# Transformer trunk: two feed-forward blocks around a gated two-branch attention mixer

A Trainium2 kernel in Tile, and a series of changes to it. Each change is traced through the code, then its result is given.

The kernel runs a feed-forward block, an input projection, two attention branches with gates, an output projection, a second feed-forward block and a final norm over 1024 tokens. The large products are Strassen style: `products` walks a list `seq` of seven products per group, and `Down` does the same for projections back to the residual; every operand is split into a high and a low part, and `mm3` issues three matmuls per bank. After each entry of `seq`, `run` calls `after` (here `store_z`, which writes projected channels to `z_d`, `zs_d` or `g_d`) and then `at_end` with a count that falls to 0, at which `hooks` start rotary, value and key preparation. Residual tiles live in `fx` and `fa`, right operands in the `ar` tiles, and short-lived data in small tag rings such as `xs` (2 slots) and `raw` (4). The framework orders accesses to each tile by the order in which the code writes them, and a new tile of a tag waits until an older one is released.

## The kernel

This version passes the check below. Parts that the changes do not touch are left out, as marked.

~~~python
from contextlib import ExitStack
import numpy as np
import concourse.bass as bass
import concourse.tile as tile
from concourse import mybir
from concourse.masks import make_identity
from concourse._compat import with_exitstack
F32 = mybir.dt.float32
F32R = mybir.dt.float32r
AF = mybir.ActivationFunctionType
ALU = mybir.AluOpType
P = 128
T = 1024
D = 1024
NC8 = D // P
NTT = T // P
FF = 2816
NF = FF // P
HD = 64
GW = 64
ROWS = T // GW
NEG = -1.0e30
BIG = 1.0e38
EPS = 1e-6
QA, KA, VA, QB, KVB, GA, GB = 0, 512, 1024, 1536, 2048, 2304, 3328
def f32v(ap):
    return ap.bitcast(F32)
@with_exitstack
def trunk_kernel(ctx, tc, x, xt, n1, wg1, wu1, wd1, nm, win, rpb, sink, wa, wb, wo,
# ... lines 30 to 33 left out
    const = ctx.enter_context(tc.tile_pool(name="const", bufs=1))
    main = ctx.enter_context(tc.tile_pool(name="main", bufs=1))
    ps = ctx.enter_context(tc.tile_pool(name="ps", bufs=4, space=bass.MemoryType.PSUM))
    dram = ctx.enter_context(tc.tile_pool(name="dram", bufs=1, space=bass.MemoryType.DRAM))
    uid = [0]
    def nm_(s):
        uid[0] += 1
        return f"{s}_{uid[0]}"
    ident = const.tile([P, P], F32, name="ident")
    make_identity(nc, ident)
    nhalf4 = const.tile([P, 4], F32, name="nhalf")
# ... lines 45 to 47 left out
    fa = main.tile([P, 4096], F32, name="fa")
    fx = {}
    def new_fx(k, dt=F32):
        fx[k] = main.tile([P, 1024], dt, tag=f"fx{k}", bufs=1, name=nm_("fx"))
        return fx[k]
    def new_ar(g, dt=F32R):
        ar[g] = main.tile([P, 4, 1024], dt, tag=f"ar{g}", bufs=1, name=nm_("ar"))
        return ar[g]
    def slot(k):
        return ar[k // 4][:, k % 4, :]
    def bank(tag):
        return ps.tile([P, 512], F32, tag=tag, name=nm_(tag))
    def raw4():
        return main.tile([P, 1024], F32, tag="raw", bufs=4, name=nm_("raw"))
    def xs4():
        return main.tile([P, 1024], F32, tag="xs", bufs=2, name=nm_("xs"))
    def ws4():
        return main.tile([P, 1024], F32R, tag="ws", bufs=8, name=nm_("ws"))
    def split(dst_hi, dst_lo, src, eng=None):
        nc.scalar.copy(dst_hi, src)
        (eng or nc.vector).tensor_tensor(dst_lo, src, f32v(dst_hi), op=ALU.subtract)
    def load_split(h, l, src_ap, a, b, r=None, eng=None):
        n = a * b
        r = raw4() if r is None else r
        nc.sync.dma_start(r[:, :n].rearrange("p (a b) -> p a b", a=a), src_ap)
        split(h[:, :n], l[:, :n], r[:, :n], eng)
        return (h[:, :n].rearrange("p (a b) -> p a b", a=a), l[:, :n].rearrange("p (a b) -> p a b", a=a))
    def w_cols(w, c0, n=P):
        return w[:, c0:c0 + n].rearrange("(c p) f -> p c f", p=P)
    def load_w(w, c0, r=None, eng=None):
        return load_split(ws4(), ws4(), w_cols(w, c0), w.shape[0] // P, P, r, eng)
    def load_gain(g):
        gb = const.tile([P, 1152], F32, tag="gain", bufs=1, name=nm_("gain"))
        nc.sync.dma_start(gb[:, :D], g.partition_broadcast(P))
        return gb[:, :D]
    def normed(h, gb, xs=None, parts=1):
        xs = xs4() if xs is None else xs
        w = D // parts
        cols = [slice(i * w, (i + 1) * w) for i in range(parts)]
        st = const.tile([P, 4], F32, tag="st", bufs=4, name=nm_("st"))
        for i, c in enumerate(cols):
            nc.scalar.activation(xs[:, c], h[:, c], AF.Square, scale=D ** -0.5, accum_out=st[:, i:i + 1])
        if parts == 2:
            nc.gpsimd.tensor_tensor(st[:, 0:1], st[:, 0:1], st[:, 1:2], op=ALU.add)
        nc.gpsimd.tensor_scalar(st[:, 0:1], st[:, 0:1], EPS, None, op0=ALU.add)
        nc.gpsimd.tensor_tensor(st[:, 2:3], st[:, 0:1], nhalf, op=ALU.pow)
        for c in cols:
            nc.vector.scalar_tensor_tensor(out=xs[:, c], in0=h[:, c], scalar=st[:, 2:3], in1=gb[:, c],
                                           op0=ALU.mult, op1=ALU.mult)
        return xs
    def turned(xs):
        pts = []
        for half in range(2):
            pt = bank("d")
            for c in range(4):
                nc.tensor.transpose(pt[:, c * P:(c + 1) * P], xs[:, (half * 4 + c) * P:(half * 4 + c + 1) * P], ident)
            pts.append(pt.rearrange("p (c t) -> p c t", c=4))
        return pts
    def mm3(banks, first, last, lhs, rhs, **kw):
        for b, r in zip(banks, rhs):
            nc.tensor.matmul(b, lhs[0], r[0], start=first, stop=False, **kw)
        for b, r in zip(banks, rhs):
            nc.tensor.matmul(b, lhs[0], r[1], start=False, stop=False, **kw)
        for b, r in zip(banks, rhs):
            nc.tensor.matmul(b, lhs[1], r[0], start=False, stop=last, **kw)
    def drain(gen, n=1 << 30):
        for _ in range(n):
            if next(gen, gen) is gen:
                return
    def res(t):
        return fx[t] if t < 4 else fa[:, (t - 4) * 1024:(t - 3) * 1024]
    def transition(pre, gain, turn_tile, post, halves=1):
        h, xs = {}, {}
        n = NTT // halves
        for base in range(0, NTT, n):
            for t in (base, base + 1):
                h[t] = pre(t)
            xs[base] = normed(h.pop(base), gain)
            yield
            for t in range(base, base + n):
                if t + 2 < base + n:
                    h[t + 2] = pre(t + 2)
                if t + 1 < base + n:
                    xs[t + 1] = normed(h.pop(t + 1), gain)
                turn_tile(t, xs.pop(t))
                if t:
                    post(t - 1)
                yield
        post(NTT - 1)
    B11, B21, T2, T1, B22, T3, T4 = range(7)
    def rhs(o):
        return [ar[o][:, k:k + 2, :].rearrange("p a (b t) -> p (a b) t", b=2) for k in (0, 2)]
    kept = []
    def to_strassen(t, xs):
        pa, pb = turned(xs)
        tt = t % 4
        cols = slice(tt * P, (tt + 1) * P)
        def put(o, src, eng=None):
            h, l = rhs(o)
            split(h[:, :, cols], l[:, :, cols], src, eng)
        x11 = res(tt)[:, :512].rearrange("p (c t) -> p c t", c=4)
        x21 = res(tt)[:, 512:].rearrange("p (c t) -> p c t", c=4)
        if t < 4:
            put(B11, pa)
            put(B21, pb)
            nc.scalar.copy(x11, pa)
            nc.scalar.copy(x21, pb)
            return
        t1 = res(t)[:, :512].rearrange("p (c t) -> p c t", c=4)
# ... lines 157 to 164 left out
        if kept:
            x12 = main.tile([P, 512], F32, tag="s1", bufs=1, name=nm_("s1"))
            nc.scalar.copy(x12.rearrange("p (c t) -> p c t", c=4), pa)
            nc.sync.dma_start(kept[0][t - 4], x12)
    def strassen_rest():
        for o, k in ((T3, 0), (T4, 512)):
            h, l = rhs(o)
            for tt in range(4):
                cols = slice(tt * P, (tt + 1) * P)
                split(h[:, :, cols], l[:, :, cols], res(tt)[:, k:k + 512].rearrange("p (c t) -> p c t", c=4))
    NP = NF // 2
    PRODUCTS = ("P1", "P2", "P5", "P6", "P7", "P3", "P4")
    RIGHT = dict(P1=B11, P2=B21, P6=T2, P5=T1, P7=T3, P3=B22, P4=T4)
    def products(src, n, after, at_end, extra, ring, by_hand=False):
        seq = [(i, p, m) for i in range(n) for p in PRODUCTS for m in range(2)]
        early = [(i, p, m) for i in (range(2, 5) if by_hand else range(3)) for p in ("P1", "P2") for m in range(2)]
        if by_hand:
            early = [(i, p, m) for p in ("P2", "P1") for i in range(2) for m in range(2)] + early
        shared = (2, 3, 4) if by_hand else (2,)
        seq = early + [s for s in seq if s not in early]
        raws, ahead, lhs, snap, bks = {}, {}, {}, [{} for _ in range(n)], [{} for _ in range(n)]
        nraw, nsn = [0], [0]
        def raw_slot():
            r = nraw[0] % (4 + len(extra))
            nraw[0] += 1
            return res(extra[r - 4]) if r >= 4 else raw4()
        def sn(kept=False):
            if kept:
                return main.tile([P, 512], F32, tag="hs", bufs=6, name=nm_("hs"))
            k = ring[nsn[0] % len(ring)]
            nsn[0] += 1
            return res(k // 2)[:, k % 2 * 512:k % 2 * 512 + 512]
        def load(i, m, half, k=None):
            if k is not None:
                nraw[0] = k
            r = raws[i, m, half] = raw_slot()
            fetch(r, i, m, half)
        def load_ahead(i):
            for m in range(2):
                ahead[i, m] = main.tile([P, 1024], F32, tag="ws", bufs=8, name=nm_("ahead"))
                fetch(ahead[i, m], i, m, 0)
        def load_early(i, m, r, part):
            if i:
                ahead[i, m] = r
                fetch(r, i, m, 0)
            else:
                if (0, m, 0) not in raws:
                    raws[0, m, 0] = raw_slot()
                fetch(raws[0, m, 0], i, m, 0, slice(4 * part, 4 * part + 4))
        def fetch(r, i, m, half, part=slice(0, NC8)):
            nc.sync.dma_start(r.rearrange("p (c f) -> p c f", f=P)[:, part], src(i, m, half)[:, part])
        def pieces(q):
            i, p, m = seq[q]
            if i and (i, p, m) in early:
                a = ahead[i, m][:, 512 if p == "P2" else 0:][:, :512]
                todo = {}
            else:
                for half in range(1 if by_hand and (i, p, m) in early else 2):
                    if (i, m, half) not in raws:
                        load(i, m, half)
                r1, r2 = raws[i, m, 0], raws.get((i, m, 1))
                a11, a12, a21, a22 = [None if r is None else r[:, k:k + 512] for r in (r1, r2) for k in (0, 512)]
                a = dict(P1=a11, P2=a12, P6=a11, P7=a21, P3=a12, P4=a22).get(p)
                if p == "P5":
                    a = main.tile([P, 512], F32, tag="s1", bufs=1, name=nm_("s1"))
# ... lines 230 to 232 left out
            def hi():
                w.append(ws4())
                nc.scalar.copy(w[0][:, :512], a)
            def lo():
                nc.vector.tensor_tensor(w[0][:, 512:], a, f32v(w[0][:, :512]), op=ALU.subtract)
                lhs[q] = w[0]
            def op(d, x, y, o):
                nc.vector.tensor_tensor(d, x, y, op=o)
            return {k: (lambda t=todo[k]: op(*t)) if k in todo else dict(hi=hi, lo=lo)[k]
                    for k in ("a", "hi", "lo", "b", "c") if k in todo or len(k) == 2}
        def prep(q):
            if q < len(seq):
                for f in pieces(q).values():
                    f()
# ... lines 247 to 274 left out
        def prep_until(n):
            while done[0] < min(n, len(seq)):
                prep(done[0])
                done[0] += 1
        begun, ended, half_done = [0], [0], {}
        def finish(q):
            if q not in half_done:
                half_done[q] = after(*seq[q], bks[seq[q][0]], snap[seq[q][0]], sn)
            return half_done[q] or iter(())
        def run():
            while begun[0] < len(seq):
                q = begun[0]
                begun[0] += 1
                prep_until(q + (1 if q < 4 else 2 if q < len(early) else 6 if by_hand and seq[q][0] <= 4 else 8))
                yield from multiply(q)
                while ended[0] < begun[0]:
                    drain(finish(ended[0]))
                    at_end(len(seq) - 1 - ended[0])
                    ended[0] += 1
        def hand_over(n):
            done[0] = begun[0] = n
            nraw[0] = 7
        return load, prep_until, run(), load_ahead, lambda *k: pieces(seq.index(k)), \
            (lambda *k: multiply(seq.index(k)), lambda *k: finish(seq.index(k))), hand_over, load_early
    def behind(prods):
        run, load_ahead = prods[2:4]
        def post(t):
            if t >= 3:
                drain(run, 10)
            if t in (3, 4):
                load_ahead(t - 2)
        return post
    def hidden(wg, wu, at_end, ring=(8, 9, 10, 11), by_hand=False):
        shared = (2, 3, 4) if by_hand else (2,)
        rooms = {}
        def room(i, key, m, sn):
            if not by_hand or i < 2 or (i, key) == (2, "P1"):
                return sn(True)
            if (i, key) not in rooms:
                rooms[i, key] = f32v(ws4()) if i == 4 else xs4() if key == "11" else \
                    const.tile([P, 1152], F32, tag="gain", bufs=1, name=nm_("kept"))
            return rooms[i, key][:, m * 512:m * 512 + 512]
        def put(i, p, src):
            nc.gpsimd.dma_start(hid[PRODUCTS.index(p), i], src)
        def after(i, p, m, bks, snap, sn):
            p1 = snap.get(("P1", m))
            if by_hand and i < 2 and p == "P2":
# ... lines 322 to 390 left out
    def pair_slots(s):
        return slot(s), slot(s + 1)
    def load_pair(dst, src, eng=None):
        r = raw4()
        nc.sync.dma_start(r, src)
        split(dst[0], dst[1], r, eng)
    SOURCE = dict(P1="B11", P2="B21", P5="B11", P6="B11", P3="B22", P7="B12", P4="B21")
    class Down:
        ORDER = ("P2", "P1", "P5", "P6", "P3", "P7", "P4")
        def __init__(self, n, w, scale, place, left=None, dram=None, loads={}, ring=(22, 24, 26), shift=0):
            self.n, self.w, self.scale, self.place, self.left, self.dram, self.loads = n, w, scale, place, left, dram, loads
            self.seq = [(k, p) for k in self.ORDER for p in range(n)]
            self.dk = [k for k in self.ORDER if k in dram]
            self.nd = (n + 1) // 2
            self.raw, self.nraw, self.done, self.ent, self.tiles, self.loaded = {}, 0, 0, {}, {}, {}
            self.TAIL = min(n, 5)
            self.ring, self.shift, self.RING = ring, shift, 4 + len(ring)
            self.W = self.Y = None
        def blocks(self, name, p, n=1):
            g, k = self.place[name][p]
            while n > 1 and self.place[name][p + n - 1] != (g, k + n - 1):
                n -= 1
            if g not in self.tiles:
                t = xs4() if isinstance(g, str) else new_ar(g, F32).rearrange("p a f -> p (a f)")
                self.tiles[g] = t.rearrange("p (c f) -> p c f", f=512)
            return self.tiles[g][:, k:k + n, :]
        def load_blocks(self, name, n=None):
            p = self.loaded.get(name, 0)
            n = self.n if n is None else min(self.n, p + n)
            while p < n:
                dst = self.blocks(name, p, min(2, n - p))
                r0 = p + (self.n if name[1] == "2" else 0)
                c0 = 512 if name[2] == "2" else 0
                k = dst.shape[1]
                nc.sync.dma_start(dst, self.w[r0 * P:(r0 + k) * P, c0:c0 + 512].rearrange("(c p) f -> p c f", p=P))
                p += k
            self.loaded[name] = n
        def load_left(self, upto):
            while self.nraw <= min(upto, len(self.dk) * self.nd - 1):
                k, a = divmod(self.nraw, self.nd)
                n = min(2, self.n - 2 * a)
                r = self.raw[self.nraw] = raw4()[:, :n * 512].rearrange("p (c f) -> p c f", f=512)
                nc.sync.dma_start(r, self.dram[self.dk[k]][2 * a:2 * a + n].rearrange("c p f -> p c f"))
                self.nraw += 1
# ... lines 435 to 456 left out
        def prep_until(self, n):
            while self.done < min(n, len(self.seq)):
                self.prep(self.done)
                self.done += 1
        def at_end(self, n):
            if n == 10:
                self.load_blocks("B11")
            elif n == 7:
                self.load_left(2)
            elif n == 6:
                self.load_blocks("B21")
            elif n in (4, 2, 0):
                self.prep_until(4 - n // 2)
        def multiply(self, e, j):
            k, p = self.seq[e]
            s, t = self.ent[e]
            b = (self.W if k in ("P1", "P6", "P7", "P4") else self.Y)[j]
            js = slice(j * P, (j + 1) * P)
            mm3([b], p == 0 and k in ("P1", "P2", "P5"), p == self.n - 1, (s[:, js], s[:, 512:][:, js]),
                [(t[:, :512], t[:, 512:])], skip_group_check=True)
        def evict(self, k, j):
            w = k in ("P1", "P6", "P7", "P4")
            t = j + (4 if k in ("P5", "P7", "P4") else 0)
            n = 1 if k in ("P5", "P6", "P7", "P3") else 0
            sl = res(t)[:, n * 512:(n + 1) * 512]
            nc.vector.scalar_tensor_tensor(out=sl, in0=(self.W if w else self.Y)[j], scalar=self.scale, in1=sl,
                                           op0=ALU.mult, op1=ALU.add)
# ... lines 484 to 500 left out
        def tail(self, j):
            for e in range(len(self.seq) - self.TAIL, len(self.seq)):
                self.multiply(e, j)
            self.evict("P4", j)
        def into(self, tr, prods):
            last, done = len(self.seq) - self.RING, 0
            first = min(5 * self.n, last - 1) if self.n > self.RING else last - 1
            for e in self.run():
                for g in {first: (0, 1), last: (2, 3, 4, 6)}.get(e, ()) if self.n > self.RING else {last: range(7)}.get(e, ()):
                    if ar[g].dtype != F32R:
                        new_ar(g)
                if done < 5 and e >= first:
                    next(tr)
                    done += 1
                if e >= last:
                    prods[1](min(8, 2 * (e - last + 1)))
            drain(tr)
    def down_ffn(wd, src):
        place = {n: [divmod(h0 + p, 8) for p in range(NP)] for n, h0 in (("B11", 0), ("B22", NP), ("B21", NP + 7), ("B12", 2 * NP + 7))}
        place["B22"][7:] = [(f"xs{k // 2}", k % 2) for k in range(4)]
        loads = {}
        for t in range(NTT):
            loads.setdefault(2 + t, []).append(lambda d, t=t: nc.sync.dma_start(res(t), src(t)))
        for name, e0 in (("B12", 8), ("B22", 19)):
            for a in range((NP + 1) // 2):
                loads.setdefault(e0 + a, []).append(lambda d, name=name: d.load_blocks(name, 2))
        return Down(NP, wd, 0.5, place, dram={k: hid[i] for i, k in enumerate(PRODUCTS)}, loads=loads)
    hid = dram.tile([len(PRODUCTS), NP, P, 512], F32, name="hid")
# ... lines 529 to 534 left out
    e_d = dram.tile([8, 8, 31, 24], F32, name="e_d")
    bias_d = dram.tile([8, P, 384], F32, name="bias_d")
# ... lines 537 to 543 left out
    def behind_ffn1(n):
        down.at_end(n)
        if n <= 60 and spread:
            nc.sync.dma_start(*spread.pop(0))
    hg = hidden(wg1, wu1, behind_ffn1, (8, 10, 9, 11), by_hand=True)
    LOADS = """
# ... lines 550 to 552 left out
    TABLE = """
# ... lines 554 to 584 left out
    def keep_busy(n):
        b = bank("g")
        for i in range(n):
            k = i % 4 * P
            nc.tensor.transpose(b[:, k:k + P], ident, ident)
    def first_stage():
        load, _, _, _, pieces, (multiply, finish), hand_over, load_early = hg
        n1c = const.tile([P, NC8], F32, name="n1c")
        ones = const.tile([P, 1], F32, name="ones")
# ... lines 594 to 616 left out
        st = [[const.tile([P, 4], F32, tag="st", bufs=4, name=nm_("st")) for _ in range(2)] for _ in range(2)]
        mean, r, pc, mm = [], [None, None], {}, {}
        def block(c, h, n):
            k = n if h else c % 2
            return res(4 + c if h else 2 * n + c // 2)[:, k * 512:k * 512 + 512]
        RIGHTS = dict(B11=B11, B21=B21, B22=B22, T1=T1, T2=T2, T3=T3, T4=T4)
        BLOCKS = dict(B11=(0, 0), B21=(0, 1), B22=(1, 1), T1=(1, 0), T2=(1, 1), T3=(0, 0), T4=(0, 1))
        def do(op, a):
# ... lines 625 to 652 left out
            elif op == "keep":
                rms["row"] = main.tile([P, 512], F32, tag="s1", bufs=1, name=nm_("s1"))
# ... lines 655 to 673 left out
            elif a[0] in RIGHTS:
# ... lines 675 to 679 left out
                if op == "hi":
                    nc.scalar.copy(h, src)
                else:
                    nc.vector.tensor_tensor(l, src, f32v(h), op=ALU.subtract)
            elif op == "load":
                i, m, half = [int(k) for k in a]
                load(i, m, half, {(0, 0): 4, (0, 1): 5, (1, 0): 6}[m, half])
            else:
                q = int(a[1]), a[0], int(a[2])
                if op == "mm":
                    if q not in mm:
                        mm[q] = multiply(*q)
                    drain(mm[q], 1)
                elif op == "x":
                    drain(finish(*q), 1)
                else:
# ... lines 696 to 698 left out
        keep_busy(28)
        for token in TABLE.split():
            op, a = token.split(":")
            do(op, a.split("."))
        hand_over(30)
    E = mybir.EngineType
    with tc.manual_schedule(engines={E.DVE, E.Activation, E.PE, E.SP, E.Pool}):
        first_stage()
    tc.no_sync_barrier()
    drain(hg[2])
    h_d = dram.tile([T, D], F32, name="h_d")
    z_d = dram.tile([GA, T], F32, name="z_d")
    zr_d = dram.tile([5, P, T], F32, name="zr_d")
    zs_d = [dram.tile([NC8 * P, T], F32R, name=f"zs_d{k}") for k in range(2)]
    g_d = dram.tile([2 * D, T], F32, name="g_d")
    u_d = dram.tile([4, P, 512], F32, name="u_d")
    y_d = dram.tile([D, T], F32, name="y_d")
    kept.append(u_d)
    gain = load_gain(nm[0])
    mix = {}
    groups = [[(12, 13), (14, 15)], [(16, 17), (0, 1)], [(4, 5), (8, 9)], [(2, 3), (6, 7)], [(10, 11), (18, 19)]]
    NG = len(groups)
    gates = [dc for dc in [*range(8, 16), *range(8)] if 18 + dc not in sum((p for g in groups for p in g), ())]
    def store_z(i, p, m, bks, snap, sn):
        a, b = groups[i][m]
        def put(ch, n, c):
            cols = slice(n * 512, (n + 1) * 512)
            if ch < 8:
                h, l = [main.tile([P, 512], F32R, tag="hs", bufs=6, name=nm_("hs")) for _ in range(2)]
                split(h, l, c)
                for d, t in zip(zs_d, (h, l)):
                    nc.gpsimd.dma_start(d[ch * P:(ch + 1) * P, cols], t)
            elif ch < 18:
                nc.gpsimd.dma_start(z_d[ch * P:(ch + 1) * P, cols], c)
            else:
                nc.gpsimd.dma_start(g_d[(ch - 18) * P:(ch - 17) * P, cols], c)
        key, src, ch, n = dict(P1=("11", "W", a, 0), P2=("11", "X", a, 0), P5=("22", "Y", b, 1), P6=("21", "W", a, 1),
                               P7=("22", "W", b, 1), P3=("21", "Y", a, 1), P4=("12", "W", b, 0))[p]
        scale = 0.125 if ch in (0, 1, 2, 3, 12, 13, 14, 15) else 1.0
        bk = bks[src, m]
        if p == "P1" and i == 2:
            snap["P1", m] = sn(True)
            nc.scalar.copy(snap["P1", m], bk)
            return
        add = None
        if p in ("P2", "P7", "P3") and not (p == "P2" and i == 2):
            c = add = snap[key, m]
        else:
            c = snap[key, m] = sn()
            if p != "P2":
                add = snap.get(("P1", m))
        if add is None:
            nc.scalar.mul(c, bk, scale)
        else:
            nc.vector.scalar_tensor_tensor(out=c, in0=bk, scalar=scale, in1=add, op0=ALU.mult, op1=ALU.add)
        if p in ("P2", "P7", "P3", "P4"):
            put(ch, n, c)
    def down1(t):
        if t >= 4:
            down.tail(t - 4)
        nc.sync.dma_start(h_d[t * P:(t + 1) * P, :], res(t))
        return res(t)
    def rope(k):
        r0 = (12 + k) * P
        if "rope" not in mix:
            mix["rope"] = [new_fx(i) for i in range(2)]
            for i in range(2):
                nc.sync.dma_start(mix["rope"][i], c_rope[i])
        x, y = xs4(), xs4()
        nc.sync.dma_start(x, z_d[r0:r0 + P, :])
        for q in range(4):
            o = r0 + 32 * (q ^ 1)
            nc.sync.dma_start(y[32 * q:32 * q + 32, :], z_d[o:o + 32, :])
        nc.vector.tensor_tensor(x, x, mix["rope"][0], op=ALU.mult)
        nc.vector.tensor_tensor(y, y, mix["rope"][1], op=ALU.mult)
        nc.vector.tensor_tensor(x, x, y, op=ALU.add)
        nc.gpsimd.dma_start(zr_d[k], x)
    def by_block(a):
        return a.rearrange("p (b j x) -> p j b x", b=NTT, x=16)
    def in_block(a):
        return a.rearrange("p (j b x) -> p j b x", b=NTT, x=16)
    def v_b():
        mix["vb"] = [new_fx(k, F32R).rearrange("p (t d) -> p t d", t=NTT) for k in (0, 1)]
        mix["vr"] = xs4()
        nc.sync.dma_start(mix["vr"], z_d[17 * P:18 * P, :])
    def order_v():
        r = xs4()
        nc.scalar.copy(in_block(r), by_block(mix["vr"]))
        mix["vr"] = r
    def turn_v():
        r = mix["vr"]
        for n in range(2):
            pt = bank("g")
            for i in range(4):
                nc.tensor.transpose(pt[:, i * P:(i + 1) * P], r[:, (4 * n + i) * P:(4 * n + i + 1) * P], ident)
            pt = pt.rearrange("p (b s d) -> p b s d", s=2, d=HD)
            for s in range(2):
                v = mix["vb"][s][:, 4 * n:4 * n + 4, :]
                split(v[:, :, :HD], v[:, :, HD:], pt[:, :, s, :])
    def halves(a):
        return a[:HD], a[HD:]
    def hi_q(src, dst, k):
        nc.scalar.copy(halves(dst)[k], halves(src)[k])
    def lo_q(src, dst, k, eng=nc.vector):
        eng.tensor_tensor(halves(dst)[1 - k], halves(src)[k], f32v(halves(dst)[k]), op=ALU.subtract)
    def load_twice(src):
        r = raw4()
        for a in halves(r):
            nc.sync.dma_start(a, src)
        return r
    def kd_b():
        return [slot(8), slot(9)]
    def kl_b():
        return [slot(10), slot(11)]
    def qs_b(t):
        return slot((12, 13, 14, 15, 20, 21, 22, 23)[t]).rearrange("p (h k) -> p h k", h=8)
    def keep_u():
        h, l = rhs(T4)
        for i in range(2):
            r = raw4()
            nc.sync.dma_start(r.rearrange("p (t f) -> p t f", t=2), u_d[2 * i:2 * i + 2].rearrange("t p f -> p t f"))
            cols = slice(i * 256, i * 256 + 256)
            v = [a[:, :, cols].rearrange("p c (t x) -> p c t x", t=2) for a in (h, l)]
            split(v[0], v[1], r.rearrange("p (t c x) -> p c t x", t=2, c=4))
    def k_b():
        for k in range(2):
            r = load_twice(zr_d[4, k * HD:(k + 1) * HD, :])
            split(in_block(kd_b()[k]), in_block(kl_b()[k]), by_block(r))
    def q_b(n):
        if n == 0:
            mix["q"] = [raw4() for _ in range(4)]
            for c in range(4):
                nc.sync.dma_start(mix["q"][c], zr_d[c])
        for c in range(4):
            src = by_block(mix["q"][c])[:, 4 * n:4 * n + 4]
            for k in range(2):
                dst = ar[3 + 2 * n][:, :, (4 * k + c) * P:(4 * k + c + 1) * P].rearrange("p t (b x) -> p t b x", x=16)
                hi_q(src, dst, k)
                lo_q(src, dst, k)
    def gate_first():
        mix["gate"] = load_w(win[0], GA + gates[0] * P, xs4())
    hooks = {}
    def at_end(n):
        for f, *a in hooks.get(n, ()):
            f(*a)
    def hook(n, *f):
        hooks.setdefault(n, []).append(f)
    for c in range(4):
        hook(14 * (NG - 1) - 8 - 3 * c, rope, c)
    hook(14 * (NG - 2) - 6, rope, 4)
    hook(14 * (NG - 2) - 12, v_b)
    hook(14 * (NG - 2) - 14, order_v)
    hook(14 * (NG - 3) - 12, turn_v)
    hook(7, q_b, 0)
    hook(6, k_b)
    hook(4, q_b, 1)
    hook(2, gate_first)
    hook(0, keep_u)
    pg = products(lambda i, m, half: w_cols(win[0], groups[i][m][half] * P), NG, store_z, at_end, (2, 3), range(8, 16))
    down.into(transition(down1, gain, to_strassen, behind(pg), 2), pg)
    kept.clear()
    strassen_rest()
    masks = const.tile([P, 1152], F32, tag="gain", bufs=1, name=nm_("masks"))
    mask_a = masks[:, :768].rearrange("p (s k) -> p s k", s=2)
    mask_b = masks[:, 768:]
    nc.sync.dma_start(mask_a, c_mask_a.rearrange("s p k -> p s k"))
    nc.sync.dma_start(mask_b, c_mask_b)
    sk = main.tile([P, 8], F32, name="sk")
    nc.sync.dma_start(sk, sink[0].partition_broadcast(P))
    nsk = main.tile([P, 8], F32, name="nsk")
    nc.vector.tensor_scalar_mul(nsk, sk, -1.0)
    drain(pg[2])
    mix["lo"] = main.tile([P, 512], F32, tag="s1", bufs=1, name=nm_("s1")).rearrange("p (k s t) -> p k s t", k=2, s=2)
    heads_a = {}
    def bias_slot(s):
        return fa[:, 768 * s:768 * s + 768].rearrange("p (e k) -> p e k", e=2)
    def load_bias(s, h):
        braw = raw4()[:, :384]
        nc.sync.dma_start(braw, bias_d[h])
        for e in range(2):
            nc.vector.tensor_tensor(bias_slot(s)[:, e, :].rearrange("p (d r w) -> p d r w", d=3, r=ROWS),
                                    braw.rearrange("p (r d w) -> p d r w", d=3, w=8),
                                    mask_a[:, e, :].rearrange("p (d r w) -> p d r w", d=3, r=ROWS), op=ALU.add)
    def prep_a(hp):
        slots = [slot(k) for k in ((12, 13, 14, 15, 20, 21) if hp % 2 == 0 else (22, 23, 8, 9, 10, 11))]
        qs, kd, kl = slots[0:2], slots[2:4], slots[4:6]
        def head(k, base, lo):
            r0 = (base + hp) * P + k * HD
            return zs_d[lo][r0:r0 + HD, :]
        for k in range(2):
            for lo, dst in enumerate((kd, kl)):
                for a in halves(dst[k]):
                    nc.gpsimd.dma_start(a, head(k, 4, lo))
            for lo in range(2):
                nc.gpsimd.dma_start(halves(qs[k])[k ^ lo], head(k, 0, lo))
            yield
        r = raw4()
        nc.sync.dma_start(r, z_d[(8 + hp) * P:(9 + hp) * P, :])
        yield
        yield
# ... lines 899 to 910 left out
    def u_half(c, n):
        h, l = rhs(((B11, T4), (B21, B22))[c // 4][n])
        return h[:, c % 4, :], l[:, c % 4, :]
    def gate(dc, steps):
        w = mix.pop("gate")
        bs = [bank("g"), bank("g")]
        for k, c in enumerate((4, 5, 6, 7, 0, 1, 2, 3)):
            mm3(bs, k == 0, k == NC8 - 1, (w[0][:, c, :], w[1][:, c, :]), [u_half(c, n) for n in range(2)])
            yield
            if k in steps:
                steps[k]()
        gt = xs4()
        for n in range(2):
            nc.scalar.copy(gt[:, n * 512:(n + 1) * 512], bs[n])
        nc.gpsimd.dma_start(g_d[dc * P:(dc + 1) * P, :], gt)
    def fetch_branch(r, w, dc):
        nc.sync.dma_start(r.rearrange("p (c f) -> p c f", f=P), w_cols(w, dc * P))
        return r
    def branch_w(w, dc, eng=None, r=None):
        t = ws4()
        if r is None:
            r = fetch_branch(raw4()[:, :512], w, dc)
        split(t[:, :512], t[:, 512:], r, eng)
        return [t[:, k:k + 512].rearrange("p (c f) -> p c f", f=P) for k in (0, 512)]
    Y_A, Y_B = ((12, 13), (14, 15), (20, 21), (22, 23)), ((4, 5), (6, 7), (0, 1), (2, 3))
    def branch_mm(bs, w, y):
        for c in range(4):
            mm3(bs, c == 0, c == 3, (w[0][:, c, :], w[1][:, c, :]),
                [[slot(k)[:, n * 512:(n + 1) * 512] for k in y[c]] for n in range(2)])
            yield
    def fetch_y(r0):
        mix["y", r0] = raw4()
        nc.sync.dma_start(mix["y", r0], y_d[r0:r0 + P, :])
    def split_y(slots, r0, eng):
        h, l = [slot(k) for k in slots]
        r = mix.pop(("y", r0))
        if r0 < 512:
            r = in_block(r)
            h, l = by_block(h), by_block(l)
        split(h, l, r, eng)
    a_order = [dc for p in range(4) for dc in (p, p + 4)]
    a_mm, a_raw = [], {}
    def branch_a(i):
        w = branch_w(wa[0], a_order[i], nc.gpsimd, a_raw.get(i))
        bs = [bank("gd"[i % 2]) for _ in range(2)]
        a_mm.append((bs, branch_mm(bs, w, Y_A)))
    def merged(dc):
        return slot((16, 17, 18, 19, 24, 25, 26, 27)[dc])
    def gate_b(dc):
        rb = xs4()
        nc.sync.dma_start(rb, g_d[D + dc * P:D + (dc + 1) * P, :])
        nc.scalar.activation(rb, rb, AF.Sigmoid)
        return rb
# ... lines 964 to 994 left out
    def small(name, n=2):
        return main.tile([P, 2], F32, tag=name, bufs=n, name=nm_(name))
# ... lines 997 to 1000 left out
                def write(o, j=j, c=c):
                    if c == 0:
                        ybox["b"] = xs4()[:, :512].rearrange("p (c t) -> p c t", c=4)
                    lo = mix["lo"][:HD, c % 2]
                    nc.scalar.copy(lo, o[HD:])
                    for s in range(2):
                        nc.vector.tensor_tensor(ybox["b"][s * HD:s * HD + HD, c, :], o[:HD, s, :], lo[:, s, :], op=ALU.add)
                    if c == 3:
                        nc.gpsimd.dma_start(y_d[:512, j * P:(j + 1) * P].rearrange("(c p) t -> p c t", p=P), ybox["b"])
# ... lines 1010 to 1088 left out
    def filling(share):
        nonlocal spent
        spent += rate * share
        drain(fill, int(spent))
        spent -= int(spent)
    def all_units():
        yield from units_b()
        yield from units_a()
# ... lines 1097 to 1099 left out
    for n in range(1 << 30):
        got = next(source, None)
        if got is not None:
            scores(got)
        pipe.insert(0, got)
# ... lines 1105 to 1109 left out
        filling(0.5)
        if len(pipe) > 1 and pipe[1] is not None:
            turn(pipe[1])
        if prep:
# ... lines 1114 to 1116 left out
        if n in (60, 61, 62):
            split_y(Y_A[n - 60], 512 + (n - 60) * P, nc.gpsimd)
        filling(0.5)
        if len(pipe) > 2 and pipe[2] is not None:
            values(pipe[2])
        pipe = pipe[:3]
        if not any(pipe):
            break
    drain(fill)
    t = new_ar(2, F32)
    for i in range(2, NC8):
        a_raw[i] = fetch_branch(t[:, (i - 2) // 2, i % 2 * 512:i % 2 * 512 + 512], wa[0], a_order[i])
    split(slot(22), slot(23), fa[:, 3072:4096])
    for t in range(4):
        new_fx(t)
    def load_h(t):
        nc.sync.dma_start(res(t), h_d[t * P:(t + 1) * P, :])
    left_d = dram.tile([4, 4, P, 512], F32, name="left_d")
    def quarter(k, p):
        m = merged(p + (4 if k in ("P2", "P4") else 0))
        return m[:, :512] if k in ("P1", "P2") else m[:, 512:]
    place = dict(B11=[(0, p) for p in range(4)], B21=[(0, 4 + p) for p in range(4)],
                 B12=[(1, p) for p in range(4)], B22=[(1, 4 + p) for p in range(4)])
    loads = {t: [lambda d, t=t: load_h(t)] for t in range(NTT)}
    loads[0].append(lambda d: d.load_left(2))
    down = Down(4, wo[0], 1.0, place, quarter, {k: left_d[i] for i, k in enumerate(("P5", "P6", "P3", "P7"))},
                loads, (8, 10))
    def a_prep(dc):
        r = raw4()
        nc.sync.dma_start(r, g_d[dc * P:(dc + 1) * P, :])
        nc.scalar.activation(r, r, AF.Sigmoid)
        return r
    def combine(p):
        a11, a12, a22 = [quarter(k, p) for k in ("P1", "P2", "P4")]
        a21 = merged(p)[:, 512:]
        s = [res(4 + 2 * (p % 2) + k // 2)[:, k % 2 * 512:k % 2 * 512 + 512] for k in range(4)]
        for i, (a, b, op) in enumerate(((a21, a22, ALU.add), (s[0], a11, ALU.subtract), (a12, s[1], ALU.subtract),
                                        (a11, a21, ALU.subtract))):
            nc.vector.tensor_tensor(s[i], a, b, op=op)
            nc.gpsimd.dma_start(left_d[i, p], s[i])
    nxt = [a_prep(a_order[i]) for i in range(2)]
    for i, dc in enumerate(a_order):
        r = nxt.pop(0)
        if i + 2 < NC8:
            nxt.append(a_prep(a_order[i + 2]))
            branch_a(i + 2)
        if i % 2 == 0:
            down.load_blocks(("B21", "B11", "B12", "B22")[i // 2])
        if i + 3 == NC8:
            new_ar(2)
        if i + 1 == NC8:
            down.prep_until(2)
        bs, mm = a_mm[i]
        drain(mm)
        for n in range(2):
            sl = slice(n * 512, (n + 1) * 512)
            nc.vector.tensor_tensor(r[:, sl], bs[n], r[:, sl], op=ALU.mult)
        nc.vector.tensor_tensor(merged(dc), merged(dc), r, op=ALU.add)
        if i % 2:
            combine(i // 2)
    gain = load_gain(n2[0])
    merge = down
    down = down_ffn(wd2[0], lambda t: h_d[t * P:(t + 1) * P, :])
    hg = hidden(wg2, wu2, down.at_end)
    def down2(t):
        if t >= 4:
            merge.tail(t - 4)
        nc.sync.dma_start(h_d[t * P:(t + 1) * P, :], res(t))
        return res(t)
    merge.into(transition(down2, gain, to_strassen, behind(hg), 2), hg)
    strassen_rest()
    drain(hg[2])
    gain = load_gain(nf)
    def finish(t):
        y = normed(res(t), gain, raw4() if t in (5, 7) else None, 2)
        for n in range(2):
            sl = slice(n * 512, (n + 1) * 512)
            nc.sync.dma_start(out2[t][:, sl], y[:, sl])
    LO, HI = slice(0, 512), slice(512, 1024)
    late = {}
    def square(t, c, k):
        y, st = late[t]
        nc.scalar.activation(y[:, c], res(t)[:, c], AF.Square, scale=D ** -0.5, accum_out=st[:, k:k + 1])
    def begin(t):
        y, st = late[t] = raw4() if t in (5, 7) else xs4(), const.tile([P, 4], F32, tag="st", bufs=4, name=nm_("st"))
        square(t, HI, 1)
        nc.gpsimd.tensor_scalar(st[:, 1:2], st[:, 1:2], EPS, None, op0=ALU.add)
        nc.vector.tensor_tensor(y[:, HI], res(t)[:, HI], gain[:, HI], op=ALU.mult)
    def rest(t):
        square(t, LO, 0)
        st = late[t][1]
        nc.gpsimd.tensor_tensor(st[:, 0:1], st[:, 0:1], st[:, 1:2], op=ALU.add)
        nc.gpsimd.tensor_tensor(st[:, 2:3], st[:, 0:1], nhalf, op=ALU.pow)
    def scale(t):
        y, st = late[t]
        nc.vector.scalar_tensor_tensor(out=y[:, LO], in0=res(t)[:, LO], scalar=st[:, 2:3], in1=gain[:, LO],
                                       op0=ALU.mult, op1=ALU.mult)
        nc.sync.dma_start(out2[t][:, LO], y[:, LO])
        nc.scalar.activation(y[:, HI], y[:, HI], AF.Copy, scale=st[:, 2:3])
        nc.scalar.dma_start(out2[t][:, HI], y[:, HI])
    for n, _ in enumerate(down.run()):
        if n in (2, 5, 8, 11):
            finish(n // 3)
        if n in (12, 13, 14, 15):
            begin(n - 8)
    for t in range(4, NTT):
        down.tail(t - 4)
        rest(t)
        if t > 4:
            scale(t - 1)
    scale(NTT - 1)
def _consts():
    half = HD // 2
    inv = np.float32(10000.0) ** (-np.arange(half, dtype=np.float32) / np.float32(half))
    ang = np.arange(T, dtype=np.float32)[:, None] * inv[None, :].astype(np.float32)
    cos = np.cos(ang).astype(np.float32)
    sin = np.sin(ang).astype(np.float32)
    rope = np.stack([np.tile(cos.T, (4, 1)), np.tile(np.concatenate([-sin.T, sin.T]), (2, 1))]).astype(np.float32)
# ... lines 1235 to 1255 left out
_INS = ['x', 'xt', 'ffn1_norm', 'ffn1_w_gate', 'ffn1_w_up', 'ffn1_w_down', 'mix_norm', 'w_in', 'na_rpb', 'sink_logit',
        'w_branch_a', 'w_branch_b', 'w_out', 'ffn2_norm', 'ffn2_w_gate', 'ffn2_w_up', 'ffn2_w_down', 'final_norm']
_OUTS = [((1, 1024, 1024), 'float32')]
def kernel(**inputs):
# ... lines 1260 to 1274 left out
    for name, v in data.items():
        a = np.ascontiguousarray(v)
        arrays[f"in_{name}_dram"] = a
        args.append(nc.dram_tensor(f"in_{name}_dram", a.shape, mybir.dt.from_np(a.dtype), kind="ExternalInput").ap())
    for i, (shape, dtype) in enumerate(_OUTS):
        dt = mybir.dt.from_np(np.dtype(dtype))
        args.append(nc.dram_tensor(f"out_{i}_dram", shape, dt, kind="ExternalOutput").ap())
# ... lines 1282 to 1288 left out
~~~

## The check

Each version is built for the chip and then run in the instruction-level simulator with its race detector on. The run must end, and the outputs must be finite and agree with the reference within bounds. A version can fail by a data race (a PSUM bank conflict among them), a semaphore race, a deadlock, NaN or inf, wrong values, a read of memory that it has not written, or a refusal by the build. The simulator fills memory that was never written with NaN and refuses most reads of bytes that still belong to an earlier tile. Tile gives a tile its slot at its first write; tiles of one tag take their slots in the order in which the code first writes them, while other ready work may be reordered; a deadlock over slots is found when the kernel is built.

## Change 1, to the kernel above

~~~diff
--- before.py
+++ after.py
@@ -1126,7 +1126,6 @@
     t = new_ar(2, F32)
     for i in range(2, NC8):
         a_raw[i] = fetch_branch(t[:, (i - 2) // 2, i % 2 * 512:i % 2 * 512 + 512], wa[0], a_order[i])
-    split(slot(22), slot(23), fa[:, 3072:4096])
     for t in range(4):
         new_fx(t)
     def load_h(t):
@@ -1139,7 +1138,7 @@
                  B12=[(1, p) for p in range(4)], B22=[(1, 4 + p) for p in range(4)])
     loads = {t: [lambda d, t=t: load_h(t)] for t in range(NTT)}
     loads[0].append(lambda d: d.load_left(2))
-    down = Down(4, wo[0], 1.0, place, quarter, {k: left_d[i] for i, k in enumerate(("P5", "P6", "P3", "P7"))},
+    down = Down(4, wo[0], 0.5, place, quarter, {k: left_d[i] for i, k in enumerate(("P5", "P6", "P3", "P7"))},
                 loads, (8, 10))
     def a_prep(dc):
         r = raw4()
~~~

The change removes the split that writes slot(22) and slot(23) from fa[:, 3072:4096], and lowers the scale of the wo Down from 1.0 to 0.5. Two things are to be checked: whether slot(22) and slot(23) hold the last pair of Y_A when branch_mm reads them, and whether 0.5 is the factor that evict must apply to W and Y before adding res(t).

`Y_A` ends with the pair (22, 23), and `branch_mm` reads it at c = 3 for each of the eight blocks in `a_order`. The printed `split_y(Y_A[n - 60], ...)` runs for n in (60, 61, 62), which fills (12, 13), (14, 15) and (20, 21) from rows 512, 640 and 768. The fourth pair came from `split(slot(22), slot(23), fa[:, 3072:4096])`, which is gone. For odd hp, `prep_a` lists 22 and 23 first, as qs, and `nc.gpsimd.dma_start(halves(qs[k])[k ^ lo], head(k, 0, lo))` puts query rows there. The last quarter of the contraction multiplies queries by `wa`, finite but not the branch output.

`evict` computes `self.scale` times W or Y plus res(t), and `load_h` fills res(t) with the residual. The kernel that agrees with the reference adds this product with 1.0; as the scale of a printed `Down`, 0.5 stands only in `down_ffn`. Nothing in the diff doubles `merged`, the operands of `combine` or `wo`, so the mixer's contribution is halved.

This is a second fault. The slots are met first, because `branch_mm` feeds `merged` before `merge.into` reaches `evict`. Both leave wrong values.

Verdict: it gives wrong values.

Result: the version gave wrong values.

~~~text
output 0 (1, 1024, 1024): relative error 3.630e-01 (under 2e-2 is asked for); farthest at (0, 811, 51): -2.9825150966644287 for 2.295910358428955
~~~

## Change 2, to the kernel above

~~~diff
--- before.py
+++ after.py
@@ -116,7 +116,7 @@
                 return
     def res(t):
         return fx[t] if t < 4 else fa[:, (t - 4) * 1024:(t - 3) * 1024]
-    def transition(pre, gain, turn_tile, post, halves=1):
+    def transition(pre, gain, turn_tile, post, halves=1, ahead=2):
         h, xs = {}, {}
         n = NTT // halves
         for base in range(0, NTT, n):
@@ -125,8 +125,9 @@
             xs[base] = normed(h.pop(base), gain)
             yield
             for t in range(base, base + n):
-                if t + 2 < base + n:
-                    h[t + 2] = pre(t + 2)
+                for k in range(t + 2, t + 1 + ahead) if base and t == base else (t + (ahead if base else 2),):
+                    if k < base + n:
+                        h[k] = pre(k)
                 if t + 1 < base + n:
                     xs[t + 1] = normed(h.pop(t + 1), gain)
                 turn_tile(t, xs.pop(t))
@@ -175,8 +176,8 @@
     NP = NF // 2
     PRODUCTS = ("P1", "P2", "P5", "P6", "P7", "P3", "P4")
     RIGHT = dict(P1=B11, P2=B21, P6=T2, P5=T1, P7=T3, P3=B22, P4=T4)
-    def products(src, n, after, at_end, extra, ring, by_hand=False):
-        seq = [(i, p, m) for i in range(n) for p in PRODUCTS for m in range(2)]
+    def products(src, n, after, at_end, extra, ring, by_hand=False, last=PRODUCTS):
+        seq = [(i, p, m) for i in range(n) for p in (last if i == n - 1 else PRODUCTS) for m in range(2)]
         early = [(i, p, m) for i in (range(2, 5) if by_hand else range(3)) for p in ("P1", "P2") for m in range(2)]
         if by_hand:
             early = [(i, p, m) for p in ("P2", "P1") for i in range(2) for m in range(2)] + early
@@ -719,6 +720,10 @@
     groups = [[(12, 13), (14, 15)], [(16, 17), (0, 1)], [(4, 5), (8, 9)], [(2, 3), (6, 7)], [(10, 11), (18, 19)]]
     NG = len(groups)
     gates = [dc for dc in [*range(8, 16), *range(8)] if 18 + dc not in sum((p for g in groups for p in g), ())]
+    def by_block(a):
+        return a.rearrange("p (b j x) -> p j b x", b=NTT, x=16)
+    def in_block(a):
+        return a.rearrange("p (j b x) -> p j b x", b=NTT, x=16)
     def store_z(i, p, m, bks, snap, sn):
         a, b = groups[i][m]
         def put(ch, n, c):
@@ -728,6 +733,9 @@
                 split(h, l, c)
                 for d, t in zip(zs_d, (h, l)):
                     nc.gpsimd.dma_start(d[ch * P:(ch + 1) * P, cols], t)
+            elif ch == 17:
+                nc.gpsimd.dma_start(in_block(z_d[ch * P:(ch + 1) * P, :])[:, :, 4 * n:4 * n + 4, :],
+                                    c.rearrange("p (j b x) -> p j b x", b=4, x=16))
             elif ch < 18:
                 nc.gpsimd.dma_start(z_d[ch * P:(ch + 1) * P, cols], c)
             else:
@@ -747,10 +755,16 @@
             c = snap[key, m] = sn()
             if p != "P2":
                 add = snap.get(("P1", m))
+        o = c
+        if ch == 17:
+            bk = bk.rearrange("p (b j x) -> p b j x", b=4, x=16)
+            o, add = [a if a is None else a.rearrange("p (j b x) -> p b j x", b=4, x=16) for a in (c, add)]
         if add is None:
-            nc.scalar.mul(c, bk, scale)
+            nc.scalar.mul(o, bk, scale)
+        elif ch == 17:
+            nc.vector.tensor_tensor(o, bk, add, op=ALU.add)
         else:
-            nc.vector.scalar_tensor_tensor(out=c, in0=bk, scalar=scale, in1=add, op0=ALU.mult, op1=ALU.add)
+            nc.vector.scalar_tensor_tensor(out=o, in0=bk, scalar=scale, in1=add, op0=ALU.mult, op1=ALU.add)
         if p in ("P2", "P7", "P3", "P4"):
             put(ch, n, c)
     def down1(t):
@@ -758,33 +772,30 @@
             down.tail(t - 4)
         nc.sync.dma_start(h_d[t * P:(t + 1) * P, :], res(t))
         return res(t)
-    def rope(k):
+    pin = tc.keep_in_program_order
+    def rope_load(k):
         r0 = (12 + k) * P
         if "rope" not in mix:
             mix["rope"] = [new_fx(i) for i in range(2)]
             for i in range(2):
                 nc.sync.dma_start(mix["rope"][i], c_rope[i])
-        x, y = xs4(), xs4()
-        nc.sync.dma_start(x, z_d[r0:r0 + P, :])
+        x, y = mix["xy"] = xs4(), xs4()
+        pin(nc.sync.dma_start(x, z_d[r0:r0 + P, :]))
         for q in range(4):
             o = r0 + 32 * (q ^ 1)
             nc.sync.dma_start(y[32 * q:32 * q + 32, :], z_d[o:o + 32, :])
-        nc.vector.tensor_tensor(x, x, mix["rope"][0], op=ALU.mult)
-        nc.vector.tensor_tensor(y, y, mix["rope"][1], op=ALU.mult)
-        nc.vector.tensor_tensor(x, x, y, op=ALU.add)
-        nc.gpsimd.dma_start(zr_d[k], x)
-    def by_block(a):
-        return a.rearrange("p (b j x) -> p j b x", b=NTT, x=16)
-    def in_block(a):
-        return a.rearrange("p (j b x) -> p j b x", b=NTT, x=16)
+    def rope(step, k):
+        x, y = mix["xy"]
+        if step == 2:
+            pin(nc.vector.tensor_tensor(x, x, y, op=ALU.add))
+            nc.gpsimd.dma_start(zr_d[k], x)
+        else:
+            a = (x, y)[step]
+            pin(nc.vector.tensor_tensor(a, a, mix["rope"][step], op=ALU.mult))
     def v_b():
         mix["vb"] = [new_fx(k, F32R).rearrange("p (t d) -> p t d", t=NTT) for k in (0, 1)]
         mix["vr"] = xs4()
-        nc.sync.dma_start(mix["vr"], z_d[17 * P:18 * P, :])
-    def order_v():
-        r = xs4()
-        nc.scalar.copy(in_block(r), by_block(mix["vr"]))
-        mix["vr"] = r
+        pin(nc.sync.dma_start(mix["vr"], z_d[17 * P:18 * P, :]))
     def turn_v():
         r = mix["vr"]
         for n in range(2):
@@ -843,12 +854,13 @@
             f(*a)
     def hook(n, *f):
         hooks.setdefault(n, []).append(f)
-    for c in range(4):
-        hook(14 * (NG - 1) - 8 - 3 * c, rope, c)
-    hook(14 * (NG - 2) - 6, rope, 4)
-    hook(14 * (NG - 2) - 12, v_b)
-    hook(14 * (NG - 2) - 14, order_v)
-    hook(14 * (NG - 3) - 12, turn_v)
+    for c in range(5):
+        n = 14 * (NG - 1) - 8 - 6 * c
+        hook(n, rope_load, c)
+        for step in range(3):
+            hook(n - 4 - step, rope, step, c)
+    hook(14 * (NG - 3) - 10, v_b)
+    hook(14 * (NG - 4) - 2, turn_v)
     hook(7, q_b, 0)
     hook(6, k_b)
     hook(4, q_b, 1)
~~~

The change stores channel 17 of z_d in block order and drops order_v, splits rope into a pinned load and three pinned steps at new hooks, and adds the parameters ahead and last. Two things are to be checked: whether turn_v finds mix["vr"] in the order that order_v produced, and whether each rope_load follows its z_d stores and the last use of the previous mix["xy"].

Channel 17 is b of `groups[1][0]`, with scale 1.0. P5 and P4 find no ("P1", 0) in snap, which only i == 2 sets, and use `nc.scalar.mul(o, bk, scale)`; P7 uses `tensor_tensor` with add in the same view as o. bk is viewed from (b j x) and c from (j b x), so c column 64*j + 16*b + x holds token 128*b + 16*j + x of its half. `put` sends it to column 128*j + 16*(4*n + b) + x, which is the map `order_v` applied. `v_b` at hook 18 loads that row block and `turn_v` reads it at hook 12.

seq has 70 entries, so hook n follows entry 69 - n. The loads at hooks 48, 42, 36, 30 and 24 follow entries 21, 27, 33, 39 and 45. Group 0, channels 12 to 15, is stored by entry 21; channel 16 ends at entry 28 and 17 at entry 30. At hook 42, and every six below, step 2 is listed before the next `rope_load` or `v_b`, so `mix["xy"]` is spent when replaced, and the pinned load there waits for its xs slot only on that add or the store to `zr_d`, both earlier in the code.

With ahead = 2 and last = PRODUCTS, both loops keep their sequence.

Verdict: it passes the check.

Result: the version passed the check.

## Change 3, on top of change 2

~~~diff
--- before.py
+++ after.py
@@ -795,7 +795,7 @@
     def v_b():
         mix["vb"] = [new_fx(k, F32R).rearrange("p (t d) -> p t d", t=NTT) for k in (0, 1)]
         mix["vr"] = xs4()
-        pin(nc.sync.dma_start(mix["vr"], z_d[17 * P:18 * P, :]))
+        nc.sync.dma_start(mix["vr"], z_d[17 * P:18 * P, :])
     def turn_v():
         r = mix["vr"]
         for n in range(2):
@@ -865,8 +865,9 @@
     hook(6, k_b)
     hook(4, q_b, 1)
     hook(2, gate_first)
-    hook(0, keep_u)
-    pg = products(lambda i, m, half: w_cols(win[0], groups[i][m][half] * P), NG, store_z, at_end, (2, 3), range(8, 16))
+    hook(1, keep_u)
+    pg = products(lambda i, m, half: w_cols(win[0], groups[i][m][half] * P), NG, store_z, at_end, (2, 3), range(8, 16),
+                  last=("P1", "P2", "P5", "P6", "P7", "P4", "P3"))
     down.into(transition(down1, gain, to_strassen, behind(pg), 2), pg)
     kept.clear()
     strassen_rest()
@@ -1195,7 +1196,7 @@
             merge.tail(t - 4)
         nc.sync.dma_start(h_d[t * P:(t + 1) * P, :], res(t))
         return res(t)
-    merge.into(transition(down2, gain, to_strassen, behind(hg), 2), hg)
+    merge.into(transition(down2, gain, to_strassen, behind(hg), 2, 3), hg)
     strassen_rest()
     drain(hg[2])
     gain = load_gain(nf)
~~~

The change unpins the mix["vr"] load, puts P4 before P3 in the last group of pg, moves keep_u to hook 1, and passes ahead=3 to the second transition. Two things are to be checked: whether every P4 matmul that reads T4 is issued before keep_u rewrites it, and whether transition calls down2 once per tile, each before its normed.

`RIGHT` gives T4 to P4 alone. Group 4 fills entries 56 to 69 of seq, and its new order puts P4 at 66 and 67 and P3 at 68 and 69. Hook 1 follows entry 68. Both P4 entries precede the `split` of `keep_u` into `rhs(T4)` in code, and the tracked dependency keeps that order; entry 69 is P3 and reads B22. In `store_z`, P4 uses W and key "12" while P3 uses Y and the "21" value left by P6, so the swap crosses no data. P3 takes no new slot from `sn()`, so the ring order stays P1, P5, P6, P4.

With halves = 2, base is 0 and then 4. At base 0 the tuple is (t + 2,). At base 4, `down2` runs for 4 and 5 first; at t = 4 the range is 6 to 7, and from t = 5 on the tuple holds 8 or more, which the bound rejects. Each tile runs once, and `normed` pops 5, 6 and 7 after they exist.

The unpinned load of `mix["vr"]` still follows channel 17's stores at entries 26 and 30, through z_d.

Verdict: it passes the check.

Result: the version passed the check.

## Change 4, on top of change 3

~~~diff
--- before.py
+++ after.py
@@ -772,26 +772,21 @@
             down.tail(t - 4)
         nc.sync.dma_start(h_d[t * P:(t + 1) * P, :], res(t))
         return res(t)
-    pin = tc.keep_in_program_order
-    def rope_load(k):
+    def rope(k):
         r0 = (12 + k) * P
         if "rope" not in mix:
             mix["rope"] = [new_fx(i) for i in range(2)]
             for i in range(2):
                 nc.sync.dma_start(mix["rope"][i], c_rope[i])
-        x, y = mix["xy"] = xs4(), xs4()
-        pin(nc.sync.dma_start(x, z_d[r0:r0 + P, :]))
+        x, y = xs4(), xs4()
+        nc.sync.dma_start(x, z_d[r0:r0 + P, :])
         for q in range(4):
             o = r0 + 32 * (q ^ 1)
             nc.sync.dma_start(y[32 * q:32 * q + 32, :], z_d[o:o + 32, :])
-    def rope(step, k):
-        x, y = mix["xy"]
-        if step == 2:
-            pin(nc.vector.tensor_tensor(x, x, y, op=ALU.add))
-            nc.gpsimd.dma_start(zr_d[k], x)
-        else:
-            a = (x, y)[step]
-            pin(nc.vector.tensor_tensor(a, a, mix["rope"][step], op=ALU.mult))
+        nc.vector.tensor_tensor(x, x, mix["rope"][0], op=ALU.mult)
+        nc.vector.tensor_tensor(y, y, mix["rope"][1], op=ALU.mult)
+        nc.vector.tensor_tensor(x, x, y, op=ALU.add)
+        nc.gpsimd.dma_start(zr_d[k], x)
     def v_b():
         mix["vb"] = [new_fx(k, F32R).rearrange("p (t d) -> p t d", t=NTT) for k in (0, 1)]
         mix["vr"] = xs4()
@@ -854,13 +849,11 @@
             f(*a)
     def hook(n, *f):
         hooks.setdefault(n, []).append(f)
-    for c in range(5):
-        n = 14 * (NG - 1) - 8 - 6 * c
-        hook(n, rope_load, c)
-        for step in range(3):
-            hook(n - 4 - step, rope, step, c)
-    hook(14 * (NG - 3) - 10, v_b)
-    hook(14 * (NG - 4) - 2, turn_v)
+    for c in range(4):
+        hook(14 * (NG - 1) - 8 - 3 * c, rope, c)
+    hook(14 * (NG - 2) - 6, rope, 4)
+    hook(14 * (NG - 2) - 12, v_b)
+    hook(14 * (NG - 3) - 12, turn_v)
     hook(7, q_b, 0)
     hook(6, k_b)
     hook(4, q_b, 1)
~~~

The change merges rope_load and the rope steps back into one unpinned rope, and moves the rope, v_b and turn_v hooks, with order_v still absent. Two things are to be checked: whether the xs tiles of rope and mix["vr"] can take their two slots in code order without a deadlock, and whether each hook reads z_d rows that store_z has already written in full.

The tag xs has 2 slots. Each `rope` takes x and then y; y is last read by the add and x by `nc.gpsimd.dma_start(zr_d[k], x)`, both written before the next `rope`. The code's order is five pairs at hooks 48, 45, 42, 39 and 36, then `mix["vr"]` at 30, then the tile of `gate_first` at 2. Every first write waits only for instructions earlier in the code, and the gate's tile has the slot that `mix["vr"]` leaves free, so no circle forms.

Hook n follows entry 69 - n, so the ropes follow entries 21, 24, 27, 30 and 33. Channel 12 is stored at entries 2 and 18, 13 at 16 and 20, 14 at 3 and 19, 15 at 17 and 21, and 16 at 6 and 28. `v_b` follows entry 39, after channel 17's stores at 26 and 30. Every row block is whole when read.

`store_z` already writes channel 17 in block order, so `turn_v`, after entry 53, transposes what it needs. It also writes fx0 and fx1 for `mix["vb"]` after the last `rope` has read its tables there.

Verdict: it passes the check.

Result: the version passed the check.

## Change 5, on top of change 3

~~~diff
--- before.py
+++ after.py
@@ -795,7 +795,7 @@
     def v_b():
         mix["vb"] = [new_fx(k, F32R).rearrange("p (t d) -> p t d", t=NTT) for k in (0, 1)]
         mix["vr"] = xs4()
-        nc.sync.dma_start(mix["vr"], z_d[17 * P:18 * P, :])
+        pin(nc.sync.dma_start(mix["vr"], z_d[17 * P:18 * P, :]))
     def turn_v():
         r = mix["vr"]
         for n in range(2):
@@ -855,7 +855,7 @@
     def hook(n, *f):
         hooks.setdefault(n, []).append(f)
     for c in range(5):
-        n = 14 * (NG - 1) - 8 - 6 * c
+        n = 14 * (NG - 1) - 4 - 6 * c
         hook(n, rope_load, c)
         for step in range(3):
             hook(n - 4 - step, rope, step, c)
~~~

The change pins the mix["vr"] load again and moves each rope_load, with its three steps, four products earlier. Two things are to be checked: whether store_z has written both halves of the z_d rows that each rope_load reads by the time its hook fires, and whether rope step 2 finishes with mix["xy"] before the next rope_load replaces it.

seq begins with the 12 early entries: P1 and P2 of groups 0, 1 and 2. Group 0 then takes P5 at 12 and 13, P6 at 14 and 15, P7 at 16 and 17, P3 at 18 and 19, and P4 at 20 and 21. Hook n follows entry 69 - n. With NG = 5 the first `rope_load` moves to hook 14*4 - 4 = 52, which follows entry 17. It reads rows 12*P to 13*P of z_d over all 1024 columns. Channel 12 is a of `groups[0][0]`: P2 stores columns 0:512 at entry 2, and P3 stores columns 512:1024 at entry 18.

`run` calls `at_end` for entry 17 before it issues entry 18, so the read stands ahead of that store in the code and no dependency makes it wait. The right half of both x and y comes from memory that nothing has written, which is NaN in the simulator.

Step 2 runs at n - 6, where it is listed before the next `rope_load`, so `mix["xy"]` is spent when replaced. The later loads, after entries 23, 29, 35 and 41, find their channels stored, and the pinned `mix["vr"]` load at hook 18 follows channel 17. The first load alone breaks.

Verdict: it produces NaN or inf.

Result: the version produced NaN or inf.

~~~text
NonfiniteError: z_d_3301 has 65536 nan elements, 50%
~~~

## Change 6, to the kernel above

~~~diff
--- before.py
+++ after.py
@@ -847,7 +847,6 @@
         hook(14 * (NG - 1) - 8 - 3 * c, rope, c)
     hook(14 * (NG - 2) - 6, rope, 4)
     hook(14 * (NG - 2) - 12, v_b)
-    hook(14 * (NG - 2) - 14, order_v)
     hook(14 * (NG - 3) - 12, turn_v)
     hook(7, q_b, 0)
     hook(6, k_b)
~~~

The change removes the hook that calls order_v, so turn_v takes mix["vr"] as v_b loads it from z_d. Two things are to be checked: whether the columns of mix["vr"] stand in the block order that the users of mix["vb"] require, and whether the xs tile that v_b fills stays live until the transposes in turn_v have read it.

`store_z` writes channel 17 with `nc.gpsimd.dma_start(z_d[ch * P:(ch + 1) * P, cols], c)`, in token order, and `v_b` loads those rows unchanged. `order_v` was the step that moved column 128*b + 16*j + x to 128*j + 16*b + x, and no hook calls it now. `turn_v` transposes columns (4*n + i)*P onward, so `mix["vb"]` block t holds tokens 128*t to 128*t + 127. `k_b` writes keys with `in_block(kd_b()[k])` from `by_block(r)`, so key column 128*j + 16*b + x is token 128*b + 16*j + x. At column 16 the key is token 128 and the value token 16. Only the 8 runs with b = j agree; the other 56 of 64 are paired wrongly.

The tag xs has 2 slots. `mix["vr"]` is filled at hook 30 and read by the transposes at hook 16; the next xs tile in the code is that of `gate_first` at hook 2, after the last `rope` at hook 36 has released its pair. The tile stays live until its readers are done.

The values are real data in the wrong rows, so branch B weighs the wrong tokens.

Verdict: it gives wrong values.

Result: the version gave wrong values.

~~~text
output 0 (1, 1024, 1024): relative error 5.679e-01 (under 2e-2 is asked for); farthest at (0, 319, 818): 6.245306968688965 for -3.5154099464416504
~~~

## Change 7, to the kernel above

~~~diff
--- before.py
+++ after.py
@@ -116,7 +116,7 @@
                 return
     def res(t):
         return fx[t] if t < 4 else fa[:, (t - 4) * 1024:(t - 3) * 1024]
-    def transition(pre, gain, turn_tile, post, halves=1):
+    def transition(pre, gain, turn_tile, post, halves=1, ahead=2):
         h, xs = {}, {}
         n = NTT // halves
         for base in range(0, NTT, n):
@@ -125,8 +125,9 @@
             xs[base] = normed(h.pop(base), gain)
             yield
             for t in range(base, base + n):
-                if t + 2 < base + n:
-                    h[t + 2] = pre(t + 2)
+                for k in range(t + 2, t + 1 + ahead) if base and t == base else (t + (ahead if base else 2),):
+                    if k < base + n:
+                        h[k] = pre(k)
                 if t + 1 < base + n:
                     xs[t + 1] = normed(h.pop(t + 1), gain)
                 turn_tile(t, xs.pop(t))
@@ -719,6 +720,10 @@
     groups = [[(12, 13), (14, 15)], [(16, 17), (0, 1)], [(4, 5), (8, 9)], [(2, 3), (6, 7)], [(10, 11), (18, 19)]]
     NG = len(groups)
     gates = [dc for dc in [*range(8, 16), *range(8)] if 18 + dc not in sum((p for g in groups for p in g), ())]
+    def by_block(a):
+        return a.rearrange("p (b j x) -> p j b x", b=NTT, x=16)
+    def in_block(a):
+        return a.rearrange("p (j b x) -> p j b x", b=NTT, x=16)
     def store_z(i, p, m, bks, snap, sn):
         a, b = groups[i][m]
         def put(ch, n, c):
@@ -728,6 +733,9 @@
                 split(h, l, c)
                 for d, t in zip(zs_d, (h, l)):
                     nc.gpsimd.dma_start(d[ch * P:(ch + 1) * P, cols], t)
+            elif ch == 17:
+                nc.gpsimd.dma_start(in_block(z_d[ch * P:(ch + 1) * P, :])[:, :, 4 * n:4 * n + 4, :],
+                                    c.rearrange("p (j b x) -> p j b x", b=4, x=16))
             elif ch < 18:
                 nc.gpsimd.dma_start(z_d[ch * P:(ch + 1) * P, cols], c)
             else:
@@ -747,10 +755,16 @@
             c = snap[key, m] = sn()
             if p != "P2":
                 add = snap.get(("P1", m))
+        o = c
+        if ch == 17:
+            bk = bk.rearrange("p (b j x) -> p b j x", b=4, x=16)
+            o, add = [a if a is None else a.rearrange("p (j b x) -> p b j x", b=4, x=16) for a in (c, add)]
         if add is None:
-            nc.scalar.mul(c, bk, scale)
+            nc.scalar.mul(o, bk, scale)
+        elif ch == 17:
+            nc.vector.tensor_tensor(o, bk, add, op=ALU.add)
         else:
-            nc.vector.scalar_tensor_tensor(out=c, in0=bk, scalar=scale, in1=add, op0=ALU.mult, op1=ALU.add)
+            nc.vector.scalar_tensor_tensor(out=o, in0=bk, scalar=scale, in1=add, op0=ALU.mult, op1=ALU.add)
         if p in ("P2", "P7", "P3", "P4"):
             put(ch, n, c)
     def down1(t):
@@ -773,18 +787,10 @@
         nc.vector.tensor_tensor(y, y, mix["rope"][1], op=ALU.mult)
         nc.vector.tensor_tensor(x, x, y, op=ALU.add)
         nc.gpsimd.dma_start(zr_d[k], x)
-    def by_block(a):
-        return a.rearrange("p (b j x) -> p j b x", b=NTT, x=16)
-    def in_block(a):
-        return a.rearrange("p (j b x) -> p j b x", b=NTT, x=16)
     def v_b():
         mix["vb"] = [new_fx(k, F32R).rearrange("p (t d) -> p t d", t=NTT) for k in (0, 1)]
         mix["vr"] = xs4()
         nc.sync.dma_start(mix["vr"], z_d[17 * P:18 * P, :])
-    def order_v():
-        r = xs4()
-        nc.scalar.copy(in_block(r), by_block(mix["vr"]))
-        mix["vr"] = r
     def turn_v():
         r = mix["vr"]
         for n in range(2):
@@ -847,13 +853,12 @@
         hook(14 * (NG - 1) - 8 - 3 * c, rope, c)
     hook(14 * (NG - 2) - 6, rope, 4)
     hook(14 * (NG - 2) - 12, v_b)
-    hook(14 * (NG - 2) - 14, order_v)
     hook(14 * (NG - 3) - 12, turn_v)
     hook(7, q_b, 0)
     hook(6, k_b)
     hook(4, q_b, 1)
     hook(2, gate_first)
-    hook(0, keep_u)
+    hook(1, keep_u)
     pg = products(lambda i, m, half: w_cols(win[0], groups[i][m][half] * P), NG, store_z, at_end, (2, 3), range(8, 16))
     down.into(transition(down1, gain, to_strassen, behind(pg), 2), pg)
     kept.clear()
@@ -1183,7 +1188,7 @@
             merge.tail(t - 4)
         nc.sync.dma_start(h_d[t * P:(t + 1) * P, :], res(t))
         return res(t)
-    merge.into(transition(down2, gain, to_strassen, behind(hg), 2), hg)
+    merge.into(transition(down2, gain, to_strassen, behind(hg), 2, 3), hg)
     strassen_rest()
     drain(hg[2])
     gain = load_gain(nf)
~~~

The change stores channel 17 of z_d in block order without order_v, moves keep_u to hook 1, and gives transition an ahead parameter, set to 3 for merge. Two things are to be checked: whether all products that read T4 are issued before keep_u rewrites it, and whether store_z gives mix["vr"] the column order that turn_v needs.

`RIGHT` gives T4 to P4, and `products` keeps the order of PRODUCTS, in which P4 comes last. Group 4 fills entries 56 to 69 of seq: P3 at 66 and 67, P4 with m = 0 at 68 and with m = 1 at 69. Hook 1 follows entry 68. `run` calls `at_end` before it issues the next entry, so `keep_u` splits the u_d blocks into all 512 columns of `rhs(T4)` ahead of entry 69. Program order then makes that entry's matmuls wait for the rewrite and read u_d's data.

Entry 69 belongs to `groups[4][1]`, (18, 19). Its W goes to channel 19, half 0: rows 128 to 255 of g_d, columns 0:512. `a_prep` takes those rows through the sigmoid as a gate, so tokens 0 to 511 get a finite but wrong gate in that block.

For channel 17, c column 64*j + 16*b + x holds token 128*b + 16*j + x, and `put` sends it to 128*j + 16*(4*n + b) + x, the order `turn_v` needs. With ahead = 3, `down2` still runs once per tile: 4 and 5, then 6 and 7. T4 alone breaks.

Verdict: it gives wrong values.

Result: the version gave wrong values.

~~~text
output 0 (1, 1024, 1024): relative error 8.752e-02 (under 2e-2 is asked for); farthest at (0, 334, 697): -2.6039350032806396 for -0.6436384320259094
~~~

## Change 8, on top of change 3

~~~diff
--- before.py
+++ after.py
@@ -125,9 +125,8 @@
             xs[base] = normed(h.pop(base), gain)
             yield
             for t in range(base, base + n):
-                for k in range(t + 2, t + 1 + ahead) if base and t == base else (t + (ahead if base else 2),):
-                    if k < base + n:
-                        h[k] = pre(k)
+                if t + 2 < base + n:
+                    h[t + 2] = pre(t + 2)
                 if t + 1 < base + n:
                     xs[t + 1] = normed(h.pop(t + 1), gain)
                 turn_tile(t, xs.pop(t))
@@ -795,7 +794,7 @@
     def v_b():
         mix["vb"] = [new_fx(k, F32R).rearrange("p (t d) -> p t d", t=NTT) for k in (0, 1)]
         mix["vr"] = xs4()
-        nc.sync.dma_start(mix["vr"], z_d[17 * P:18 * P, :])
+        pin(nc.sync.dma_start(mix["vr"], z_d[17 * P:18 * P, :]))
     def turn_v():
         r = mix["vr"]
         for n in range(2):
~~~

The change restores the fixed two-tile lookahead in transition, leaving ahead unused, and pins the mix["vr"] load. Two things are to be checked: whether transition, called with ahead as 3, still runs down2 once per tile before that tile's normed, and whether the pinned load can get its xs slot in program order after the rope tiles without a deadlock.

`transition` keeps the parameter `ahead=2` in its signature, so the call with 2, 3 binds halves = 2 and an ahead that no line reads. At base 0, pre runs for 0 and 1, then 2 at t = 0 and 3 at t = 1; t = 2 fails the bound of 4. At base 4, pre runs for 4 and 5, then 6 at t = 4 and 7 at t = 5, and t = 6 fails the bound of 8. `normed` pops tile t + 1 only after its pre. Each `down2`, with its `merge.tail(t - 4)` for t of 4 and above, runs once and in order.

The tag xs has 2 slots. The last `rope_load`, c = 4, takes both at hook 24; its steps are at hooks 20, 19 and 18. At hook 18 step 2 is listed before `v_b`, because the loop over c adds its hooks first. The pinned load therefore follows the pinned add in program order. It needs the slot of x, released by the store to zr_d[4], or of y, released by the add; both stand earlier in the code and wait for nothing later. Pinning closes no circle.

Verdict: it passes the check.

Result: the version passed the check.
